# A change to a kernel

A Trainium2 kernel in raw Bass. Each change is traced through the code before it is run; then its result is given, and at the end why.

## The inputs

From the reference program:

~~~python
D_MODEL = 1024
BATCH = 1
SEQ = 256
DEPTH = 2
POOL_WIDTH = D_MODEL // 4
POOL_WINDOWS = (2, 4, 8, 16)
POOL_GROUPS = len(POOL_WINDOWS)
POOL_GROUP_DIM = POOL_WIDTH // POOL_GROUPS
CONV_WIDTH = D_MODEL // 4
CONV_K = 3
HEAD_DIM = 64
ATTN_HEADS = 8
ATTN_WIDTH = ATTN_HEADS * HEAD_DIM
ROPE_DIM = HEAD_DIM // 4
ROPE_THETA = 500000.0
MOBA_BLOCK = 256
MOBA_TOPK = 3
Q_CHUNK = 32
N_BRANCH = 3
IN_WIDTH = POOL_WIDTH + 3 * CONV_WIDTH + 3 * ATTN_WIDTH + N_BRANCH * D_MODEL
D_FF = -(-8 * D_MODEL // (3 * 256)) * 256
EPS = 1e-6
NEG = -1e30
POS_OFFSET_MAX = 1024
CHUNK = 64
Q_BLOCK = 128
MLA_HEADS = 8
DIFF_HEADS = 4
FOX_HEADS = 4
D_MIX = (MLA_HEADS + DIFF_HEADS + FOX_HEADS) * HEAD_DIM
MLA_Q_RANK = 384
MLA_KV_RANK = 256
MLA_NOPE = 64
MLA_ROPE = 32
MLA_V = HEAD_DIM
DIFF_QK = HEAD_DIM // 2
DIFF_V = HEAD_DIM
DIFF_ROT = DIFF_QK // 4
DIFF_W = DIFF_HEADS * HEAD_DIM
FOX_W = FOX_HEADS * HEAD_DIM
N_EXPERTS = 16
N_GROUPS = 4
GROUP_SIZE = N_EXPERTS // N_GROUPS
def setup_inputs(seed=0):
    out = dict(first_inputs(seed))
    for name, value in second_inputs(seed + 1).items():
        if name != "x":
            out[name + "_2"] = value
    return out
def setup_inputs(seed=0):
    import zlib
    import numpy as np
    out = dict(_drawn_inputs(seed))
    spreads = {}
    factors = {'q_norm_w': 4.896,
     'k_norm_w': 3.933,
     'mla_q_norm_g_2': 8.0,
     'mla_kv_norm_g_2': 6.269,
     'diff_lam_q1_2': 3.51,
     'diff_lam_k1_2': 6.007,
     'diff_subln_g_2': 2.831}
    for name, (base, spread) in spreads.items():
        noise = np.random.default_rng([zlib.crc32(name.encode()), seed]).standard_normal(out[name].shape)
        drawn = base * np.exp(spread * noise) if base else spread * noise
        out[name] = jnp.asarray(drawn.astype(out[name].dtype))
    for name, factor in factors.items():
        out[name] = (out[name] * factor).astype(out[name].dtype)
    return out
~~~

## The kernel

This version passes the check below. Parts that the changes do not touch are left out, as marked.

~~~python
from contextlib import ExitStack
import numpy as np
import concourse.bass as bass
from concourse import mybir
F32 = mybir.dt.float32
F32R = mybir.dt.float32r
I32 = mybir.dt.int32
ALU = mybir.AluOpType
ACT = mybir.ActivationFunctionType
AX = mybir.AxisListType
P = 128
T = 256
D = 1024
KD = D // P
NT = T // P
LAYERS = 2
COLS = 512
# ... lines 18 to 23 left out
ROT = 16
# ... lines 25 to 70 left out
IN2 = 2212
CQ, CKV, KR = 384, 256, 32
# ... lines 73 to 76 left out
NE, FE = 16, 512
ALPHA = (2 * LAYERS) ** 0.25
CAP = 64
# ... lines 80 to 91 left out
GROUP = 8
# ... lines 93 to 108 left out
    def __init__(self, sem, per, prime=0, per2=0):
        self.sem, self.per, self.prime, self.per2 = sem, per, prime, per2
    def at(self, l, k):
        return self.sem, l * self.per + (k + self.prime)
    def at2(self, l, k):
        return self.sem, l * self.per2 + (k + self.prime + LAYERS * self.per)
# ... lines 115 to 136 left out
def constants():
# ... lines 138 to 151 left out
    def rows(a):
        return np.ascontiguousarray(np.broadcast_to(a.reshape(-1), (P, a.size)))
    fold = (np.arange(P)[:, None] % 32 == np.arange(NE)[None, :]).astype(np.float32)
    return {"c_fold": fold, "c_ident": ident, "c_mask": mask, "c_mask2": mask2, "c_tri": tri, "c_count": count.reshape(P, 2 * T),
            "c_slot": rows(np.tile(np.arange(1, CAP + 1), 2).astype(np.float32)), "c_freq": rows(freq), "c_order": rows(order), "c_lam": rows(lam)}
def program(nc, A, out):
    with ExitStack() as top:
        def sb(name, shape, dt=F32, ctx=top):
            return ctx.enter_context(nc.sbuf_tensor(name, shape, dt))
        def sem(name):
            return top.enter_context(nc.semaphore(name))
        def counted(name, per, prime=0, per2=0):
            return Count(sem(name), per, prime, per2)
        gp = top.enter_context(nc.psum_tensor("gp", [P, 2, NT, COLS], F32))
        mp = top.enter_context(nc.psum_tensor("mp", [P, 4, COLS], F32))
        raw = sb("raw", [P, RAW, UNITS])
        halves = ExitStack()
        whi = sb("whi", [P, SPLIT, UNITS], F32R, ctx=halves)
        wlo = sb("wlo", [P, SPLIT, UNITS], F32R, ctx=halves)
        halves.close()
        raw_deep = sb("raw_deep", [P, 2 * SPLIT, UNITS])
        x = sb("x", [P, NT, D])
        turned = ExitStack()
        xt_hi = sb("xt_hi", [P, KD, T], F32R, ctx=turned)
        xt_lo = sb("xt_lo", [P, KD, T], F32R, ctx=turned)
        turned.close()
        xfs = ExitStack()
        xf = sb("xf", [P, KD, T], ctx=xfs)
        xfs.close()
        xg_first = sb("xg_first", [P, KD, GROUP * CAP])
# ... lines 182 to 199 left out
        one = ExitStack()
        acc = sb("acc", [P, 2, D], ctx=one)
        grow = sb("grow", [P, 2, D], ctx=one)
# ... lines 203 to 205 left out
        crows = sb("crows", [KD, P], ctx=one)
        cact = sb("cact", [P, KD], ctx=one)
        csig = sb("csig", [P, KD], ctx=one)
        qkw = sb("qkw", [P, LAYERS, 2, HD], ctx=one)
        poolw = sb("poolw", [P, LAYERS, 2, P], ctx=one)
        modc = sb("modc", [P, 6, KD], ctx=one)
        scol = sb("scol", [P, 2, KD], ctx=one)
        mix = ExitStack()
# ... lines 214 to 227 left out
        mix.close()
        ffn = ExitStack()
# ... lines 230 to 233 left out
        xn2 = sb("xn2", [P, NT, D], ctx=ffn)
        ffn.close()
        one.close()
        two = ExitStack()
        lnw = sb("lnw", [P, 2, D], ctx=two)
        mask2 = sb("mask2", [P, 3 * P], ctx=two)
        tri = sb("tri", [P, P], ctx=two)
        centred = ExitStack()
        cen = sb("cen", [P, NT, D], ctx=centred)
        centred.close()
        h_lo = sb("h_lo", [P, NT, D], F32R, ctx=two)
# ... lines 245 to 251 left out
        rw = sb("rw", [P, KD, 32], ctx=two)
# ... lines 253 to 255 left out
        cgc = sb("cgc", [P, CQ + CKV], ctx=two)
        subc = sb("subc", [P, HD], ctx=two)
        lamt = sb("lamt", [P, 2, DW], ctx=two)
        lame = sb("lame", [P, 2], ctx=two)
        nlam = sb("nlam", [P, 1], ctx=two)
# ... lines 261 to 267 stand in the diff
        rt1 = sb("rt1", [P, NT * MH * KR], ctx=latent)
        rt2 = sb("rt2", [P, NT * MH * KR], ctx=latent)
        latent.close()
        xg_second = sb("xg_second", [P, KD, GROUP * CAP], ctx=two)
# ... lines 272 to 282 left out
        gs = sb("gs", [P, 8], ctx=two)
        gr = sb("gr", [P, 8], ctx=two)
        den = sb("den", [P, NT], ctx=two)
        dg = sb("dg", [P, NT, NE], ctx=two)
# ... lines 287 to 292 stand in the diff
        km = sb("km", [P, NT, MH, MQ], ctx=heads)
        vm = sb("vm", [P, NT, MH, HD], ctx=heads)
        fq = sb("fq", [P, NT, FH, FW], ctx=heads)
        fk = sb("fk", [P, NT, FH, FW], ctx=heads)
        od = sb("od", [P, NT, DH * HD], ctx=heads)
        qkt = sb("qkt", [P, 2, 4 * P], ctx=heads)
        sc2 = sb("sc2", [P, 3, 3 * P], ctx=heads)
        pt2 = sb("pt2", [P, 3 * P], ctx=heads)
# ... lines 301 to 314 stand in the diff
        o = u[:, :, 0:COLS]
        stationary = {"xt": (xt_hi, xt_lo), "bt": (bt_hi, bt_lo), "at": (at_hi, at_lo)}
        landed = [counted(f"landed{i}", 16 * G_LAYER // RAW, 0, 16 * (S2_MOE // RAW + TURNS)) for i in range(RAW)]
        raw_read = [counted(f"raw_read{i}", G_LAYER // RAW, 1, S2_MOE // RAW + TURNS) for i in range(RAW)]
# ... lines 319 to 399 left out
        silu2_done = counted("silu2_done", 0, 0, NE)
        ab2_ready = counted("ab2_ready", 0, 0, NE)
        ab2_turned = counted("ab2_turned", 0, 0, NE)
        abt_taken = counted("abt_taken", 0, 0, NE)
# ... lines 404 to 407 left out
        y_taken = counted("y_taken", 0, 0, 4)
# ... lines 409 to 413 left out
        pick_ready = counted("pick_ready", 0, 0, NT * NE // GROUP)
        gathered = counted("gathered", 0, 0, 2 * KD)
        xg_dve = counted("xg_dve", 0, 0, KD // 2 + KD)
        xg_act = counted("xg_act", 0, 0, KD // 2)
        hh_ready = counted("hh_ready", 0, 0, 2)
# ... lines 419 to 424 stand in the diff
        ag_ready = counted("ag_ready", 0, 0, NE)
        yx_ready = counted("yx_ready", 0, 0, NE)
        y_done = counted("y_done", 0, 0, 1)
        out_done = sem("out_done")
# ... lines 429 to 433 left out
        def weights(item, l):
            kind, n = item
            if kind == "ada":
                vec, i = divmod(n % (6 * ADA), ADA)
                return A["w_ada"][(l + 1) % LAYERS if n >= 6 * ADA else l, 2 * P * i:2 * P * (i + 1), D * vec:D * (vec + 1)], 2, D
# ... lines 439 to 442 left out
            if n < S_BR + 2:
                return A[("p_pool", "p_conv")[n - S_BR]][l, :, :], 2, D
# ... lines 445 to 455 left out
            return A["w_down"][l, P * first:P * (first + units), :], units, D
        def weights2(s, l):
            if s < S2_UQ:
                j, h = divmod(s, 2)
                wide = min(COLS, IN2 - COLS * j)
# ... lines 461 to 468 left out
        def expert_weights(l, e, i):
            if i < 4:
                rows = A["exp_w_gate_2" if i % 2 == 0 else "exp_w_up_2"][l, e, 4 * P * (i // 2):4 * P * (i // 2 + 1), :]
                return rows.rearrange("(k p j) n -> p k (j n)", p=P, j=2)
# ... lines 473 to 490 left out
        def early(n):
            part = raw[:, n] if n < RAW else raw_deep[:, n - RAW]
            return parts_of(part, 2, D)
# ... lines 494 to 499 left out
        def job_operands(j):
            if j < MH:
                return qm[:, :, j, :], km[:, :, j, :], vm[:, :, j, :], MQ ** -0.5, mask2
            if j < MH + 2 * DH:
                i = j - MH
                return (pr[:, :, C_DQ + DW * i:C_DQ + DW * (i + 1)], pr[:, :, C_DK + DW * i:C_DK + DW * (i + 1)],
                        pr[:, :, C_DV + HD * (i // 2):C_DV + HD * (i // 2 + 1)], DW ** -0.5, mask2)
            i = j - MH - 2 * DH
            return fq[:, :, i, :], fk[:, :, i, :], pr[:, :, C_FV + HD * i:C_FV + HD * (i + 1)], HD ** -0.5, mask
        MOD_BANK = (0, 1, 0, 2, 0, 2)
        bank_gu, bank_y, bank_tr, bank_xg = gp[:, 0, 0, :], gp[:, 0, 1, :], gp[:, 1, 0, :], gp[:, 1, 1, :]
        small = bank_tr
        first_banks = (bank_xg, bank_tr, bank_y, bank_gu, bank_xg, bank_tr, bank_y, bank_xg)
        assert NE == 2 * GROUP and KD == GROUP and GROUP * CAP == COLS
        abt = sg2
# ... lines 515 to 579 left out
        def _(pool):
# ... lines 581 to 593 left out
            for l in range(LAYERS):
                pool.wait_ge(*x_final.at(l, 0))
                for i, vec in enumerate((2, 5)):
                    pool.dma_start(grow[:, i, :],
                                   A["b_ada"][l, D * vec:D * (vec + 1)].partition_broadcast(P)).then_inc(grow_in.sem, 16)
# ... lines 599 to 631 left out
        def _(act):
            for l in range(LAYERS):
                rows = ((A["b_ada"][l], PC_BADA, 48), (A["norm1_w"][l], PC_N1, KD), (A["norm2_w"][l], PC_N2, KD),
# ... lines 635 to 640 left out
            act.activation(csig[:, :], mp[:, 2, 0:KD], ACT.Sigmoid).then_inc(csig_ready, 1)
            act.wait_ge(x_in, 16)
            for l in range(LAYERS):
                def split(s, l=l):
# ... lines 645 to 648 left out
                    act.activation(slot(whi, s % SPLIT, units, cols), slot(raw, g % RAW, units, cols),
                                   ACT.Copy).then_inc(hi_done.sem, 1)
                def high_plain(bank, f, dst):
                    act.wait_ge(*tr_done.at(l, f))
                    act.activation(dst, chunks(mp[:, bank, :]), ACT.Copy).then_inc(ft_hi.sem, 1)
                def high(f, dst):
                    act.wait_ge(*ft_ready.at(l, ft_index(f) + 1))
                    act.activation(dst, chunks(ft[:, f % 2, :]), ACT.Copy).then_inc(ft_hi.sem, 1)
# ... lines 657 to 659 left out
                def normalise(xn, i):
                    for t in range(NT):
                        act.activation(xn[:, t, :], x[:, t, :], ACT.Square, accum_out=ssq[:, t:t + 1]).then_inc(sq_done.sem, 1)
                    root(i, NT)
                    act.wait_ge(*rr_ready.at(l, i + 1))
                    for t in range(NT):
                        act.activation(xn[:, t, :], x[:, t, :], ACT.Copy, scale=rr[:, t:t + 1]).then_inc(xn_ready.sem, 1)
                def take_w_in(j):
                    act.wait_ge(*w_used.at(l, JOB_END[j] + 1))
                    if j < 5:
                        act.activation(u[:, 0, COLS * j:COLS * (j + 1)], gp[:, j % 2, 0, :], ACT.Copy).then_inc(pair_free[j % 2].sem, 1)
                    else:
                        act.activation(gl[:, :, COLS * (j - 5):COLS * (j - 4)], gp[:, j % 2, :, :], ACT.Copy).then_inc(pair_free[j % 2].sem, 2)
# ... lines 673 to 681 left out
                for s in range(10):
# ... lines 683 to 688 left out
                    if s == 5:
                        act.wait_ge(*pair_free[0].at(l, 2))
                        act.wait_ge(*pair_free[1].at(l, 2))
                        for t in range(NT):
                            act.activation(gl[:, t, 0:D], u[:, t, 0:D], ACT.Square).then_inc(sq_done.sem, 1)
                    if s == 6:
                        root(1, 2 * NT * HEADS)
                for i in range(12):
# ... lines 697 to 699 left out
                    if i == 0:
                        act.wait_ge(*qkt_done.at(l, 1))
                        for b in range(4):
                            dst = (qt, kt)[b // 2][:, 2 * (b % 2):2 * (b % 2) + 2, :]
                            act.activation(dst, chunks(mp[:, b, :]), ACT.Copy).then_inc(qkt_taken.sem, 1)
                    if i == 1:
                        act.wait_ge(*pct_done.at(l, 1))
                        for b, dst in enumerate((pp[:, :, PAD:PAD + T], zp[:, :, PAD:PAD + T], bg[:, :, :])):
                            act.activation(dst, chunks(mp[:, b, :]), ACT.Copy).then_inc(pct_taken.sem, 1)
                    h = i - 2
                    if 0 <= h < HEADS:
                        act.wait_ge(*s_max.at(l, h + 1))
                        for t, (a, b) in enumerate(((0, P), (P, 3 * P))):
                            act.activation(sc[:, h % 2, a:b], sc[:, h % 2, a:b], ACT.Exp, bias=nmax[:, h % 2, t:t + 1],
                                           accum_out=rsum[:, h % 2, t:t + 1]).then_inc(e_done.sem, 1)
                    h = i - 3
                    if 0 <= h < HEADS:
                        act.wait_ge(*pt_done.at(l, h + 1))
                        act.activation(pt[:, :], mp[:, 2, 0:3 * P], ACT.Copy).then_inc(pt_taken.sem, 1)
# ... lines 719 to 737 left out
                for s in range(S_FF, S_DOWN):
# ... lines 739 to 741 left out
                    if r == 2:
# ... lines 743 to 748 left out
                        act.activation(sg[:, :, 0:wide], gp[:, q % 2, :, 0:wide], ACT.Silu).then_inc(silu_done.sem, 1)
# ... lines 750 to 761 left out
            for l in range(LAYERS):
                def split(s, l=l):
# ... lines 764 to 767 left out
                    act.activation(slot(whi, s % SPLIT, units, cols), parts_of(part, units, cols),
                                   ACT.Copy).then_inc(hi_done.sem, 1)
                def high(bank, f, dst, n=2):
                    act.wait_ge(*tr_done.at2(l, f + 1))
                    act.activation(dst, mp[:, bank, 0:T * n].rearrange("p (k t) -> p k t", k=n), ACT.Copy).then_inc(ft_hi.sem, 1)
# ... lines 773 to 775 left out
                def take(q, dst):
                    act.wait_ge(*w_used.at2(l, job2_end(q) + 1))
                    act.activation(dst, gp[:, q % 2, 0, 0:dst.shape[-1]], ACT.Copy).then_inc(pair_free[q % 2].sem, 1)
# ... lines 779 to 783 left out
                for s in range(S2_UQ):
                    split(s + 2)
                    if s % 2:
                        j = s // 2
                        take(j, pr[:, 0, COLS * j:min(COLS * (j + 1), IN2)])
                    if s == 3:
                        act.wait_ge(*pair_free[0].at2(l, 2))
                        act.wait_ge(*pair_free[1].at2(l, 2))
                        for t in range(NT):
                            act.activation(rt1[:, 0:CQ], pr[:, t, 0:CQ], ACT.Square, accum_out=lsum4[:, t:t + 1]).then_inc(mla_sq.sem, 1)
                            act.activation(rt2[:, 0:CKV], pr[:, t, CQ:CQ + CKV], ACT.Square, accum_out=lsum4[:, 2 + t:3 + t]).then_inc(mla_sq.sem, 1)
# ... lines 795 to 812 left out
                for i in range(AJ + 4):
                    if i < AJ:
                        act.wait_ge(*t2_done.at2(l, i + 1))
                        w = job_width(i)
                        act.activation(qkt[0:w, i % 2, :], mp[0:w, 0, :], ACT.Copy).then_inc(t2_taken.sem, 1)
                    j = i - 2
                    if 0 <= j < AJ:
# ... lines 820 to 822 left out
                        for t, (a, b) in enumerate(((0, P), (P, 3 * P))):
                            act.activation(sc2[:, j % 3, a:b], sc2[:, j % 3, a:b], ACT.Exp, bias=nmax2[:, j % 3, t:t + 1],
                                           accum_out=rsum2[:, j % 3, t:t + 1]).then_inc(e2_done.sem, 1)
                    j = i - 3
                    if 0 <= j < AJ:
                        act.wait_ge(*p2_done.at2(l, j + 1))
                        act.activation(pt2[:, :], mp[:, 2, 0:3 * P], ACT.Copy).then_inc(p2_taken.sem, 1)
# ... lines 830 to 835 left out
                for b in (1, 3):
                    act.wait_ge(*tr_done.at2(l, X2_H + b + 1))
                    act.activation(xf[:, 2 * b:2 * b + 2, :], chunks(mp[:, b, :]), ACT.Copy).then_inc(xf_act.sem, 1)
                act.wait_ge(*h_ready.at2(l, 2))
                for t in range(NT):
                    act.activation(h_hi[:, t, :], x[:, t, :], ACT.Copy).then_inc(hh_ready.sem, 1)
                act.wait_ge(*logits_done.at2(l, 1))
                act.activation(rsc[:, :, :], small[:, 0:NT * NE].rearrange("p (t n) -> p t n", t=NT), ACT.Sigmoid).then_inc(rsc_ready.sem, 1)
                def last_use(e, i):
                    _, _, read, before = ring2(unit_at(e, i))
# ... lines 846 to 859 stand in the diff
                        act.activation(xg[0][:, c, :], first_banks[c], ACT.Copy).then_inc(xg_act.sem, 1)
                    silu_x(0)
                    for e in range(1, NE):
                        take_turned(e - 1)
                        silu_x(e)
                        result(e - 1)
                    take_turned(NE - 1)
                    result(NE - 1)
                    for c in (silu2_done, abt_taken):
                        act.sem_inc(c.sem, NE)
# ... lines 870 to 879 stand in the diff
                dense = act.value_load(dense_i[0:1, 0:1], min_val=0, max_val=1)
                with act.If(dense == 0):
                    gathered_experts()
                with act.Else():
# ... lines 884 to 892 left out
        def _(dve):
# ... lines 894 to 901 left out
            def ada(n, g, l, lk):
# ... lines 903 to 906 left out
                w, a = slot(raw, g % RAW, 2, D), acc[:, vec % 2, :]
# ... lines 908 to 923 left out
            def split2(s, l):
# ... lines 925 to 927 left out
                dve.tensor_tensor(slot(wlo, s % SPLIT, units, cols), parts_of(part, units, cols),
                                  slot(whi, s % SPLIT, units, cols).bitcast(F32), ALU.subtract).then_inc(read.sem, 1)
            for l in range(LAYERS):
                def lk(ins):
                    link(ins, l * CHAIN)
                def angles():
# ... lines 934 to 944 left out
                    lk(dve.tensor_scalar(angk[:, :, :, :], angk[:, :, :, :], nearest, None, ALU.subtract))
# ... lines 946 to 984 left out
                def split(s, l=l):
# ... lines 986 to 988 left out
                    dve.tensor_tensor(slot(wlo, s % SPLIT, units, cols), slot(raw, g % RAW, units, cols),
                                      slot(whi, s % SPLIT, units, cols).bitcast(F32), ALU.subtract).then_inc(raw_read[g % RAW].sem, 1)
# ... lines 991 to 996 left out
                def take_mod(vec, l=l):
# ... lines 998 to 1003 left out
                    else:
                        src = gp[:, 0, vec, 0:KD] if l == 0 and vec < 2 else mp[:, MOD_BANK[vec], 0:KD]
                        dve.tensor_tensor(modc[:, vec, :], src, pcol[:, l, KD * vec:KD * (vec + 1)], ALU.add).then_inc(mod_taken.sem, 1)
                def norm_columns(i, vec, l=l):
                    dve.wait_ge(*mod_taken.at(l, vec + 2))
                    at = (PC_N1, PC_N2)[i]
                    lk(dve.scalar_tensor_tensor(out=scol[:, i, :], in0=modc[:, vec + 1, :], scalar=1.0,
                                                in1=pcol[:, l, at:at + KD], op0=ALU.add, op1=ALU.mult))
# ... lines 1012 to 1018 left out
                def row_norm(i):
                    dve.wait_ge(*sq_done.at(l, 2 * i + 2))
                    dve.tensor_scalar(rv[:, 0:NT], ssq[:, :], 1.0 / D, EPS, ALU.mult, ALU.add).then_inc(rv_ready.sem, 1)
                    rsqrt(i, NT)
                def low(f, hi, lo):
                    dve.wait_ge(*ft_hi.at(l, f + 1))
                    dve.tensor_tensor(lo, chunks(ft[:, f % 2, :]), hi.bitcast(F32), ALU.subtract).then_inc(ft_lo.sem, 1)
# ... lines 1026 to 1030 left out
                def lows(f0, n, dst, c0, bank0=0):
                    hi, lo = dst
                    for b in range(n):
                        c = c0 + 2 * b
                        dve.wait_ge(*ft_hi.at(l, f0 + b + 1))
                        dve.tensor_tensor(lo[:, c:c + 2, :], chunks(mp[:, bank0 + b, :]), hi[:, c:c + 2, :].bitcast(F32),
                                          ALU.subtract).then_inc(ft_lo.sem, 1)
# ... lines 1038 to 1056 left out
                def take_w_in(j):
                    dve.wait_ge(*w_used.at(l, JOB_END[j] + 1))
                    dve.tensor_copy(u[:, 1, COLS * j:COLS * (j + 1)], gp[:, j % 2, 1, :]).then_inc(pair_free[j % 2].sem, 1)
                def qk_norm_rope(stage):
                    qk = u[:, :, 0:2 * COLS].rearrange("p t (h d) -> p t h d", d=HD)
                    n = 2 * NT * HEADS
                    half = ROT // 2
# ... lines 1064 to 1133 left out
                def merge(b, n):
# ... lines 1135 to 1139 left out
                    dve.tensor_tensor(m if b == 0 else gate, gp[:, q % 2, :, :], gate, ALU.mult).then_inc(pair_free[q % 2].sem, 2)
# ... lines 1141 to 1145 left out
                def residual(q, n, i, tmp):
                    dve.wait_ge(*w_used.at(l, JOB_END[q] + 1))
                    gb = grow[:, i, COLS * n:COLS * (n + 1)].unsqueeze(1).broadcast_to((P, NT, COLS))
                    dve.tensor_tensor(tmp, gp[:, q % 2, :, :], gb, ALU.mult).then_inc(pair_free[q % 2].sem, 2)
# ... lines 1150 to 1231 left out
                for s in range(S_FF, S_DOWN):
# ... lines 1233 to 1239 left out
                    if r == 3:
# ... lines 1241 to 1243 left out
                        dve.tensor_tensor(ab[:, :, 0:wide], gp[:, q % 2, :, 0:wide], sg[:, :, 0:wide], ALU.mult).then_inc(ab_ready.sem, 1)
# ... lines 1245 to 1273 left out
            def layer_norm(src, roots, rows, lk, paired=False):
# ... lines 1275 to 1283 left out
                dve.wait_ge(*rows)
# ... lines 1285 to 1305 left out
            for l in range(LAYERS):
                def lk(ins):
                    link(ins, l * CHAIN2 + (base2 + CHAIN2))
                def spread(f0, units, dst):
                    hi, lo = dst
                    for b, n in enumerate(units):
                        c = 2 * b
                        dve.wait_ge(*ft_hi.at2(l, f0 + (b + 1)))
                        dve.tensor_tensor(lo[:, c:c + n, :], mp[:, b, 0:T * n].rearrange("p (k t) -> p k t", k=n),
                                          hi[:, c:c + n, :].bitcast(F32), ALU.subtract).then_inc(ft_lo.sem, 1)
# ... lines 1316 to 1361 left out
                lk(dve.tensor_tensor(fz[:, :, :], pr[:, :, C_FF:C_FF + FH], fbc[:, :].unsqueeze(1).broadcast_to((P, NT, FH)), ALU.add))
# ... lines 1363 to 1366 left out
                lk(dve.tensor_tensor(nlam[:, :], lame[:, 1:2], lame[:, 0:1], ALU.subtract))
                lk(dve.tensor_tensor(nlam[:, :], nlam[:, :], lami[:, :], ALU.subtract))
                dve.wait_ge(*fl_ready.at2(l, 1))
                lk(dve.tensor_scalar(fz[:, :, :], fz[:, :, :], 0.0, None, ALU.min))
                dve.tensor_tensor(fz[:, :, :], fz[:, :, :], fl[:, :, :], ALU.subtract).then_inc(logf_ready.sem, 1)
                for s in range(S2_UQ, S2_OUT):
# ... lines 1373 to 1377 left out
                    else:
                        for t in range(NT):
                            kv = gp[:, q % 2, t, :].rearrange("p (h d) -> p h d", h=4)
# ... lines 1381 to 1386 left out
                kr = pr[:, :, C_KR:C_KR + KR].unsqueeze(2)
# ... lines 1388 to 1390 left out
                for c in (C_DQ, C_DK):
                    rotate(pr[:, :, c:c + 2 * DH * DW].rearrange("p t (h d) -> p t h d", d=DW)[:, :, :, 0:DROT], 2, 2 * DH, DROT)
                dve.sem_inc(diff_ready.sem, 1)
                up = HD ** 0.5
                for dst, c in ((fq, C_FQ), (fk, C_FK)):
                    lk(dve.tensor_copy(dst[:, :, :, 0:HD], pr[:, :, c:c + FH * HD].rearrange("p t (h d) -> p t h d", d=HD)))
# ... lines 1397 to 1402 left out
                for i in range(AJ + 4):
                    j = i - 1
                    if 0 <= j < AJ:
                        scale, m = job_operands(j)[3:]
# ... lines 1407 to 1409 left out
                        lk(dve.scalar_tensor_tensor(out=sc2[:, j % 3, :], in0=mp[:, 1, 0:3 * P], scalar=scale,
# ... lines 1411 to 1442 left out
                for s in range(S2_OUT, S2_MOE):
                    if s + 2 < S2_MOE:
                        split2(s + 2, l)
                    if s % 2 == (S2_OUT + 1) % 2:
# ... lines 1447 to 1450 left out
                        dve.scalar_tensor_tensor(out=xs, in0=xs, scalar=ALPHA, in1=gp[:, q % 2, :, :], op0=ALU.mult, op1=ALU.add).then_inc(x2_sum.sem, 1)
# ... lines 1452 to 1458 left out
                def beats(dst, v):
# ... lines 1460 to 1464 left out
                    lk(dve.tensor_tensor(e_, vj, vi, ALU.is_gt))
# ... lines 1466 to 1472 left out
                for t in range(NT):
                    dve.wait_ge(*hh_ready.at2(l, t + 1))
                    dve.tensor_tensor(h_lo[:, t, :], x[:, t, :], h_hi[:, t, :].bitcast(F32), ALU.subtract).then_inc(hl_ready.sem, 1)
# ... lines 1476 to 1493 left out
                lk(dve.tensor_scalar(many[:, :], many[:, :], float(CAP), None, ALU.is_gt))
# ... lines 1495 to 1497 left out
                def select(group):
                    if group:
                        dve.wait_ge(*gathered.at2(l, KD * group))
                    shape = (P, GROUP, CAP)
                    for t in range(NT):
                        dve.tensor_tensor(pick[:, t, :].rearrange("p (r n) -> p r n", r=GROUP),
                                          slots[:, 0:CAP].unsqueeze(1).broadcast_to(shape),
                                          key[:, t, GROUP * group:GROUP * (group + 1)].unsqueeze(2).broadcast_to(shape),
                                          ALU.is_equal).then_inc(pick_ready.sem, 1)
                select(0)
                def select_gates(e):
                    if e:
                        dve.wait_ge(*ax_turned.at2(l, e))
                    for t in range(NT):
                        ins = dve.tensor_scalar(place[:, t, :], slots[:, :], key[:, t, e:e + 1], dg[:, t, e:e + 1],
                                                ALU.is_equal, ALU.mult)
                    ins.then_inc(place_ready.sem, 1)
                def take_tokens(group, c, bank):
                    dve.wait_ge(*gathered.at2(l, KD * group + c + 1))
                    dve.tensor_copy(xg[group][:, c, :], bank).then_inc(xg_dve.sem, 1)
                def gate_up(e):
# ... lines 1519 to 1534 stand in the diff
                        for j in range(2):
                            ins = dve.scalar_tensor_tensor(out=by_pairs(cen[:, t, :], j), in0=in_pairs(x[:, t, :], j), scalar=ALPHA,
                                                           in1=by_pairs(y, j), op0=ALU.mult, op1=ALU.add)
                            ins.then_inc(y_taken.sem, 1)
                    dve.wait_ge(*y_taken.at2(l, 4))
# ... lines 1540 to 1544 left out
                def every_expert():
# ... lines 1546 to 1554 left out
                    with dve.Fori(0, NE) as e:
                        dve.wait_ge(*silu2_done.at2(l, e + 1))
                        for t in range(NT):
                            ins = dve.scalar_tensor_tensor(out=ab2[:, t, :], in0=gp[:, 1, t, :], scalar=dg[:, t, bass.ds(e, 1)],
                                                           in1=sg2[:, t, :], op0=ALU.mult, op1=ALU.mult)
# ... lines 1560 to 1562 left out
                        ins.then_inc(ab2_ready.sem, 1)
                        dve.wait_ge(*down_done.at2(l, e + 1))
                        for n in range(2):
                            ys = cen[:, :, COLS * n:COLS * (n + 1)]
# ... lines 1567 to 1573 stand in the diff
                dense = dve.value_load(dense_i[0:1, 0:1], min_val=0, max_val=1)
                with dve.If(dense == 0):
                    gathered_experts()
                with dve.Else():
# ... lines 1578 to 1583 left out
        def _(pe):
# ... lines 1585 to 1590 left out
            pe.transpose(mp[:, 2, 0:KD], crows[:, :], ident[0:KD, 0:KD]).then_inc(c_turned, 1)
# ... lines 1592 to 1594 left out
            def sum_mod(vec, l):
# ... lines 1596 to 1600 left out
                else:
                    bank = gp[:, 0, vec, :] if l == 0 and vec < 2 else mp[:, MOD_BANK[vec % 6], :]
                    for c in range(KD):
                        mm = pe.matmul(bank[:, c:c + 1], a[:, P * c:P * (c + 1)], ones[:, 0:1], start=True, stop=True)
                mm.then_inc(acc_read.sem, 1)
            for l in range(LAYERS):
                def product(s):
# ... lines 1608 to 1611 left out
                    for q, c0, wide, parts, first, last, name in group_jobs(s):
# ... lines 1613 to 1615 left out
                        for t in range(NT):
                            ts = slice(P * t, P * (t + 1))
                            for n, (unit, chunk) in enumerate(parts):
                                for m, (a, w) in enumerate(((a_hi, w_hi), (a_hi, w_lo), (a_lo, w_hi))):
                                    mm = pe.matmul(gp[:, q % 2, t, 0:wide], a[:, chunk, ts], w[:, unit, c0:c0 + wide],
# ... lines 1621 to 1647 left out
                def scores(h):
                    if h >= 2:
                        pe.wait_ge(*s_max.at(l, h - 1))
                    r, c = slice(HD * (h % 2), HD * (h % 2) + HD), h // 2
# ... lines 1652 to 1749 left out
            for l in range(LAYERS):
                def multiply(s, q, units, cols, chunk0, src, first, last):
# ... lines 1752 to 1757 left out
                    for t in range(NT):
                        ts = slice(P * t, P * (t + 1))
                        for unit in range(units):
                            for m, (a, w) in enumerate(((a_hi, w_hi), (a_hi, w_lo), (a_lo, w_hi))):
                                mm = pe.matmul(gp[:, q % 2, t, 0:cols], a[:, chunk0 + unit, ts], w[:, unit, :],
# ... lines 1763 to 1788 left out
                for b in range(3):
                    turn(b, pr, 2 * P * b, 2 if b < 2 else 1).then_inc(tr_done.sem, 1)
# ... lines 1791 to 1862 left out
                for c in range(KD):
# ... lines 1864 to 1878 left out
                def gather(group, c, bank):
                    if c == 0:
                        pe.wait_ge(*pick_ready.at2(l, NT * (group + 1)))
                    for t in range(NT):
                        for h in (h_hi, h_lo):
                            mm = pe.matmul(bank, h[:, t, P * c:P * (c + 1)], pick[:, t, :],
                                           start=t == 0 and h is h_hi, stop=t == 1 and h is h_lo)
                    mm.then_inc(gathered.sem, 1)
                def side_by_side(e, i, a, chunk0, column0, order, bank, first, last):
# ... lines 1888 to 1892 left out
                    for c in range(4):
                        for n, (w, read) in enumerate(units):
                            columns = slice(CAP * order[n], CAP * (order[n] + 1))
                            mm = pe.matmul(bank[columns, :], a[:, chunk0 + c, column0:column0 + CAP], w[:, c, :],
# ... lines 1897 to 1899 left out
                def gate_up(e, half):
                    side_by_side(e, 2 * half, xg[e // GROUP], 4 * half, CAP * (e % GROUP), (1, 0), bank_gu, half == 0, half == 1)
                def down(e):
                    pe.wait_ge(*ag_ready.at2(l, e + 1))
                    for i in range(4, 6):
                        part, there, read, before = ring2(unit_at(e, i))
                        pe.wait_ge(*there.at2(l, 16 * (before + 1)))
                        w = parts_of(part, 2, D)
                        for c in range(2):
                            chunk = 2 * (i - 4) + c
                            for n in range(2):
                                mm = pe.matmul(bank_y[CAP * n:CAP * (n + 1), :], ag[:, CAP * chunk:CAP * (chunk + 1)], w[:, c, COLS * n:COLS * (n + 1)],
                                               start=chunk == 0, stop=chunk == 3)
                        mm.then_inc(read.sem, 1)
                def turn_gathered(e):
                    pe.wait_ge(*ax_ready.at2(l, e + 1))
                    pe.wait_ge(*place_ready.at2(l, e + 1))
                    for t in range(NT):
                        pe.transpose(bank_tr[:, T + P * t:T + P * (t + 1)], place[:, t, :], ident[:, :])
                    for c in range(4):
# ... lines 1920 to 1931 stand in the diff
                        pe.wait_ge(*xg_act.at2(l, 2 * half + 2))
                        pe.wait_ge(*xg_dve.at2(l, 2 * half + 2))
                    if e == GROUP:
                        pe.wait_ge(*xg_dve.at2(l, 4 * half + 8))
                def next_group(e):
                    if e < KD:
                        pe.wait_ge(*xg_dve.at2(l, KD // 2 + e))
                        gather(1, e, bank_xg)
                def gathered_experts():
                    pe.wait_ge(*hl_ready.at2(l, NT))
                    for c in range(KD):
                        if c >= 4:
                            before = first_banks[:c].index(first_banks[c]) if c < 7 else 4
                            taken = xg_act if before % 2 else xg_dve
                            pe.wait_ge(*taken.at2(l, before // 2 + 1))
                        gather(0, c, first_banks[c])
                    for half in range(2):
                        tokens_ready(0, half)
                        gate_up(0, half)
                    next_group(0)
                    for e in range(1, NE):
                        tokens_ready(e, 0)
                        pe.wait_ge(*ax_ready.at2(l, e))
# ... lines 1955 to 1968 left out
                def every_expert():
                    for e in range(NE):
                        pe.wait_ge(*y_added.at2(l, e + 1))
                        for i in range(6):
                            if i == 4:
                                pe.wait_ge(*ab2_ready.at2(l, e + 1))
                                for k in range(4):
                                    for t in range(NT):
                                        mm = pe.transpose(mp[:, k // 2, T * (k % 2) + P * t:T * (k % 2) + P * (t + 1)], ab2[:, t, P * k:P * (k + 1)], ident[:, :])
                                mm.then_inc(ab2_turned.sem, 1)
                                pe.wait_ge(*abt_taken.at2(l, e + 1))
                            part, there, read, before = ring2(unit_at(e, i))
                            pe.wait_ge(*there.at2(l, 16 * (before + 1)))
                            if i < 4:
                                w = parts_of(part, 4, COLS)
                                for t in range(NT):
                                    for c in range(4):
                                        mm = pe.matmul(gp[:, i % 2, t, :], xf[:, 4 * (i // 2) + c, P * t:P * (t + 1)], w[:, c, :],
                                                       start=c == 0 and i < 2, stop=c == 3 and i >= 2)
                            else:
                                w = parts_of(part, 2, D)
                                for t in range(NT):
                                    for c in range(2):
                                        for n in range(2):
                                            mm = pe.matmul(gp[:, n, t, :], abt[:, i - 4, T * c + P * t:T * c + P * (t + 1)], w[:, c, COLS * n:COLS * (n + 1)],
# ... lines 1994 to 2001 left out
                    for c, n in ((gathered, 2 * KD), (ax_turned, NE), (y_done, 1)):
# ... lines 2003 to 2015 left out
def kernel(**inputs):
# ... lines 2017 to 2024 left out
    for name, a in arrays.items():
        A[name.removeprefix("in_")] = nc.dram_tensor(name, a.shape, mybir.dt.from_np(a.dtype), kind="ExternalInput").ap()
    out = nc.dram_tensor("out_0", (1, T, D), F32, kind="ExternalOutput").ap()
    program(nc, A, out)
    return run_bass_kernel_spmd(nc, [arrays], core_ids=[0]).results[0]["out_0"]
~~~

## The check

Each version is built for the chip and then run in the instruction-level simulator with its race detector on. The run must end, and the outputs must be finite and agree with the reference within bounds. A version can fail by a data race, a semaphore race, a deadlock, NaN or inf, wrong values, a read of memory that it has not written, or a refusal by the build. The simulator fills memory that was never written with NaN and refuses most reads of bytes that still belong to an earlier tile.

## Change 1, to the kernel above

~~~diff
--- before.py
+++ after.py
@@ -261,7 +261,22 @@
         lamq = sb("lamq", [P, 4, DW], ctx=two)
         lami = sb("lami", [P, 1], ctx=two)
         fbc = sb("fbc", [P, FH], ctx=two)
-        pr = sb("pr", [P, NT, IN2], ctx=two)
+        mixed = ExitStack()
+        pr = sb("pr", [P, NT, IN2], ctx=mixed)
+        mixed.close()
+        every = ExitStack()
+        sg2 = sb("sg2", [P, NT, COLS], ctx=every)
+        ab2 = sb("ab2", [P, NT, COLS], ctx=every)
+        every.close()
+        yx_hi = sb("yx_hi", [P, COLS], F32R, ctx=two)
+        yx_lo = sb("yx_lo", [P, COLS], F32R, ctx=two)
+        back = sb("back", [P, T], F32R, ctx=two)
+        pick = sb("pick", [P, NT, GROUP * CAP], F32R, ctx=two)
+        ag = sb("ag", [P, 4 * CAP], ctx=two)
+        gx = sb("gx", [CAP, COLS], ctx=two)
+        ax = sb("ax", [CAP, COLS], ctx=two)
+        place = sb("place", [P, NT, 2 * CAP], ctx=two)
+        back_gates = sb("back_gates", [P, NT * IN2 - 6 * COLS - 3 * T], ctx=two)
         latent = ExitStack()
         mt_hi = sb("mt_hi", [P, 6, T], F32R, ctx=latent)
         mt_lo = sb("mt_lo", [P, 6, T], F32R, ctx=latent)
@@ -287,6 +302,7 @@
         slots = sb("slots", [P, 2 * CAP], ctx=two)
         key = sb("key", [P, NT, NE], ctx=two)
         many = sb("many", [P, 1], ctx=two)
+        gate_of = sb("gate_of", [P, 1], ctx=two)
         dense_i = sb("dense_i", [P, 1], I32, ctx=two)
         heads = ExitStack()
         qm = sb("qm", [P, NT, MH, MQ], ctx=heads)
@@ -301,14 +317,8 @@
         heads.close()
         raw_more = sb("raw_more", [P, RAW, UNITS], ctx=two)
         h_hi = sb("h_hi", [P, NT, D], F32R, ctx=two)
-        pick = sb("pick", [P, NT, GROUP * CAP], F32R, ctx=two)
         two.close()
-        sg2, ab2 = pr[:, :, 0:COLS], pr[:, :, COLS:2 * COLS]
-        ag, yx = pr[:, 0, COLS:COLS + 4 * CAP], pr[:, 0, D:D + COLS]
-        gx, ax = pr[0:CAP, 1, 0:COLS], pr[0:CAP, 1, COLS:D]
-        place = pr[:, :, D + COLS:D + COLS + 2 * CAP]
         xg = (xg_first, xg_second)
-        back = cgc[:, 0:T]
         oa = cen
         xn1 = gl[:, :, 0:D]
         merged = u[:, :, 3 * COLS:5 * COLS]
@@ -419,6 +429,8 @@
         hl_ready = counted("hl_ready", 0, 0, 2)
         silux = counted("silux", 0, 0, NE)
         ax_ready = counted("ax_ready", 0, 0, NE)
+        yl_ready = counted("yl_ready", 0, 0, NE)
+        gate_ready = counted("gate_ready", 0, 0, NE)
         place_ready = counted("place_ready", 0, 0, NE)
         ax_turned = counted("ax_turned", 0, 0, NE)
         back_ready = counted("back_ready", 0, 0, NE)
@@ -846,14 +858,15 @@
                     return read.at2(l, before + 1)
                 def take_turned(e):
                     act.wait_ge(*ax_turned.at2(l, e + 1))
-                    act.activation(back, bank_tr[:, T:2 * T], ACT.Copy).then_inc(back_ready.sem, 1)
-                    act.activation(ag, bank_tr[:, 0:T], ACT.Copy).then_inc(ag_ready.sem, 1)
+                    act.activation(ag[:, :], bank_tr[:, 0:T], ACT.Copy).then_inc(ag_ready.sem, 1)
+                    act.activation(back_gates[:, 0:T], bank_tr[:, T:2 * T], ACT.Copy, accum_out=gate_of[:, :]).then_inc(gate_ready.sem, 1)
                 def silu_x(e):
                     act.wait_ge(*last_use(e, 3))
-                    act.activation(gx, bank_gu[CAP:2 * CAP, :], ACT.Silu).then_inc(silux.sem, 1)
+                    act.activation(gx[:, :], bank_gu[CAP:2 * CAP, :], ACT.Silu).then_inc(silux.sem, 1)
                 def result(e):
                     act.wait_ge(*last_use(e, 5))
-                    act.activation(yx, bank_y, ACT.Copy).then_inc(yx_ready.sem, 1)
+                    act.wait_ge(*gate_ready.at2(l, e + 1))
+                    act.activation(yx_hi[:, :], bank_y, ACT.Copy, scale=gate_of[:, :]).then_inc(yx_ready.sem, 1)
                 def gathered_experts():
                     for c in range(1, KD, 2):
                         act.wait_ge(*gathered.at2(l, c + 1))
@@ -870,10 +883,10 @@
                 def every_expert():
                     with act.Fori(0, NE) as e:
                         act.wait_ge(*gu_done.at2(l, e + 1))
-                        act.activation(sg2, gp[:, 0, :, :], ACT.Silu).then_inc(silu2_done.sem, 1)
+                        act.activation(sg2[:, :, :], gp[:, 0, :, :], ACT.Silu).then_inc(silu2_done.sem, 1)
                         act.wait_ge(*ab2_turned.at2(l, e + 1))
-                        act.activation(abt, mp[:, 0:2, :], ACT.Copy).then_inc(abt_taken.sem, 1)
-                    for c, n in ((silux, NE), (back_ready, NE), (ag_ready, NE), (yx_ready, NE), (xg_act, KD // 2)):
+                        act.activation(abt[:, :, :], mp[:, 0:2, :], ACT.Copy).then_inc(abt_taken.sem, 1)
+                    for c, n in ((silux, NE), (gate_ready, NE), (ag_ready, NE), (yx_ready, NE), (xg_act, KD // 2)):
                         act.sem_inc(c.sem, n)
                 act.wait_ge(*flag_ready.at2(l, 1))
                 act.sem_inc(loads, 1)
@@ -1519,16 +1532,29 @@
                     _, _, read, before = ring2(unit_at(e, 3))
                     dve.wait_ge(*read.at2(l, before + 1))
                     dve.wait_ge(*silux.at2(l, e + 1))
-                    dve.tensor_tensor(ax, gx, bank_gu[0:CAP, :], ALU.mult).then_inc(ax_ready.sem, 1)
+                    dve.tensor_tensor(ax[:, :], gx[:, :], bank_gu[0:CAP, :], ALU.mult).then_inc(ax_ready.sem, 1)
+                def way_back(e):
+                    dve.wait_ge(*gate_ready.at2(l, e + 1))
+                    dve.tensor_scalar(back[:, :], back_gates[:, 0:T], 0.0, None, ALU.is_gt).then_inc(back_ready.sem, 1)
+                def low_result(e):
+                    dve.wait_ge(*yx_ready.at2(l, e + 1))
+                    dve.scalar_tensor_tensor(out=yx_lo[:, :], in0=bank_y, scalar=gate_of[:, :], in1=yx_hi[:, :].bitcast(F32),
+                                             op0=ALU.mult, op1=ALU.subtract).then_inc(yl_ready.sem, 1)
                 def gathered_experts():
                     for c in range(0, KD, 2):
                         take_tokens(0, c, first_banks[c])
                     select(1)
                     for e in range(NE):
+                        if e:
+                            way_back(e - 1)
                         select_gates(e)
                         gate_up(e)
                         if e < KD:
                             take_tokens(1, e, bank_xg)
+                        if e:
+                            low_result(e - 1)
+                    way_back(NE - 1)
+                    low_result(NE - 1)
                     dve.wait_ge(*y_done.at2(l, 1))
                     for t in range(NT):
                         y = mp[:, 2 * t:2 * t + 2, :].rearrange("p a n -> p (a n)")
@@ -1567,7 +1593,7 @@
                             dve.tensor_tensor(ys, ys, gp[:, n, :, :], ALU.add).then_inc(y_halves.sem, 1)
                         dve.wait_ge(*y_halves.at2(l, e * 2 + 2))
                         dve.sem_inc(y_added.sem, 1)
-                    for c, n in ((pick_ready, NT * (NE // GROUP - 1)), (xg_dve, KD // 2 + KD), (ax_ready, NE), (place_ready, NE), (y_taken, 4)):
+                    for c, n in ((pick_ready, NT * (NE // GROUP - 1)), (xg_dve, KD // 2 + KD), (ax_ready, NE), (place_ready, NE), (back_ready, NE), (yl_ready, NE), (y_taken, 4)):
                         dve.sem_inc(c.sem, n)
                 dve.wait_ge(*flag_ready.at2(l, 1))
                 dve.sem_inc(loads, 1)
@@ -1920,12 +1946,14 @@
                         mm = pe.transpose(bank_tr[:, CAP * c:CAP * (c + 1)], ax[:, P * c:P * (c + 1)], ident[0:CAP, 0:CAP])
                     mm.then_inc(ax_turned.sem, 1)
                 def scatter(e):
-                    pe.wait_ge(*yx_ready.at2(l, e + 1))
                     pe.wait_ge(*back_ready.at2(l, e + 1))
+                    pe.wait_ge(*yl_ready.at2(l, e + 1))
                     for t in range(NT):
-                        for half in range(2):
-                            rows = slice(CAP * half, CAP * (half + 1))
-                            mm = pe.matmul(mp[:, 2 * t + half, :], back[rows, P * t:P * (t + 1)], yx[rows, :], start=e == 0, stop=e == NE - 1)
+                        for y in (yx_hi, yx_lo):
+                            for half in range(2):
+                                rows = slice(CAP * half, CAP * (half + 1))
+                                mm = pe.matmul(mp[:, 2 * t + half, :], back[rows, P * t:P * (t + 1)], y[rows, :],
+                                               start=e == 0 and y is yx_hi, stop=e == NE - 1 and y is yx_lo)
                     return mm
                 def tokens_ready(e, half):
                     if e == 0:
~~~

### Trace

1. Hunks in order.
- Tensors: `pr` moves into a closed stack `mixed`. `sg2`/`ab2` become tensors in `every`, also closed. `yx_hi`, `yx_lo`, `back`, `pick`, `ag`, `gx`, `ax`, `place`, `back_gates` are allocated in `two` from the same offset.
- `gate_of` [P,1] is new; `pick` leaves its place after `h_hi`; the `pr` slices and the `cgc` alias go.
- Semaphores: `yl_ready` and `gate_ready` are added, NE each.
- ACT: `take_turned` writes `ag` first, then `back_gates` with `accum_out=gate_of`. `result` scales by `gate_of` into `yx_hi`. The dense increments change.
- DVE: `way_back` and `low_result` are added and placed in the loop; dense increments for `back_ready` and `yl_ready`.
- PE: `scatter` waits `back_ready` and `yl_ready`, and does eight F32R matmuls per expert.

2. Space. `pr` is 2·2212 = 4424 words. The replacements are 512+512+256+1024+256+512+512+256 = 3840 words. `back_gates` is 4424−3072−768 = 584, and 3840+584 = 4424. Offsets after it are unchanged until `gate_of`, while `pick` gives up 4096 bytes per partition at the end. `[:, 0:T]` needs 256 of the 584 words.

3. What does the overlay share? `yx_hi` is words 0–511, `yx_lo` 512–1023, `back` 1024–1279, `pick` 1280–2303; `sg2` is 0–1023 and `ab2` 1024–2047. `select(0)` writes `pick` on either branch, so on the dense branch `ab2` lands on part of it. Both writers are DVE, and PE reads `pick` only in `gather`, which the printed dense path never calls. The dense `ab2` write also sits behind `silu2_done`. The Trainium skill's Vector engine page says a next op normally does not start until the pipe empties, with exceptions when an instruction is not held, so this is not proof, but no stale value is read.

4. Is `pr` still being read when `select(0)` writes `pick`? Attention reads of `pr` feed the out projection, whose result DVE takes at `x2_sum`, and `select(0)` follows on DVE after the normalised rows and the router. Layer 1 overwrites `pr` only after `w_used`, set by PE products that follow the layer 0 gathers and depend on its result. That is ordered.

5. Values. `place[:, t, :]` holds the gate where `slots == key`, with slots 1..64 tiled twice. Transposed, partition s of `bank_tr[:, T:2*T]` has at most one nonzero over 256 tokens, so the sum in `gate_of[s]` is that gate, and 0 for an empty slot. `is_gt` 0 gives the 0/1 matrix, provided gates are positive; the scores come from `ACT.Sigmoid`, but the normalisation lines are left out. `yx_hi + yx_lo` is gate·y split in two, and 0/1 is exact in F32R. The product equals the old back·yx.

6. Legality. `low_result` has one PSUM input, an SBUF input and an SBUF pointer scalar. F32R outputs come from ACT and DVE as `hi`/`lo` already do. Both matmul operands are F32R. `scale` as a column appears in `normalise`, and `accum_out` without clearing on `ssq`. Start is set only for e = 0 with `yx_hi`; the `yx_lo` matmul then accumulates in the same bank. Row half 0 always goes to bank 2t and half 1 to 2t+1, so two row tiles never share a bank.

7. Is `back_gates` or `gate_of` overwritten early? ACT's `take_turned(e-1)` waits `ax_turned` = e, which needs `ax_ready` = e from DVE `gate_up(e-1)`. In DVE trip e−1, `way_back(e-2)` precedes that, so `back_gates` is safe. But `low_result(e-2)`, which reads `gate_of`, comes after `gate_up(e-1)`. What orders it?

8. The PE loop body is left out. In the earlier, passing version `take_turned(e-1)` wrote the single `back` behind only `ax_turned` = e, while `scatter(e-2)` read it. For that to be race-free, `scatter(e-2)` has to precede the last transpose of `turn_gathered(e-1)` on PE, whose matmuls start and complete in program order by the skill's Tensor engine page. `scatter(e-2)` now waits `yl_ready` = e−1, so `low_result(e-2)` is done before `ax_turned` = e. Example e = 2: `yl_ready` ≥ 1, then `ax_turned` 2, then `gate_of` for expert 1 is written.

9. The same chain covers `bank_y`. `down(e-1)` waits `ag_ready` = e, which comes after `ax_turned` = e, so after `low_result(e-2)`. `low_result` itself waits `yx_ready`, so ACT and DVE do not meet in that bank.

10. Swapped order in `take_turned`: `ag_ready` no longer covers the read of `bank_tr[:, T:2*T]`. The next `turn_gathered(e)` follows `scatter(e-1)`, which waits `back_ready` = e, behind `gate_ready` = e. That closes it.

11. Other reuse. `back` is rewritten by `way_back(e-1)` behind `gate_ready` = e, which implies `scatter(e-2)`. `yx_hi` is rewritten after `last_use(e-1, 5)`, after `down(e-1)`. `yx_lo` follows `yx_ready`. ACT reads `gate_of` after its own `gate_ready` wait.

12. Deadlock? `scatter(e-1)` needs `low_result(e-1)` in DVE trip e, behind `gate_up(e)` and `take_tokens(1, e)`. PE must therefore issue `gate_up(e)` and `next_group(e)` before `scatter(e-1)`. If `scatter` sits in trip e+1, the printed `ax_ready` wait at its head agrees. The body is unseen, and a scatter ahead of `next_group(e)` would hang; the prologue does `gate_up(0)` then `next_group(0)`, which suits the safe order. The tail calls `way_back(15)` and `low_result(15)`, giving 16 each.

13. Counts: `gate_ready` 16 by ACT and `back_ready`, `yl_ready` 16 by DVE on both branches, matching `counted(..., NE)`.

14. Weighing: no printed line yields a fault. The riskiest new access is `low_result` reading `gate_of` and `bank_y` after `gate_up`; `pe.wait_ge(*yl_ready.at2(l, e + 1))`, with the PE order inferred, closes it. The remaining risk is the unseen PE order. The forecast is a pass.

Verdict before the run: it passes the check (chance of passing: 82 in 100).

### Result

The version passed the check. It also gave the right result on a Trainium2 chip.

## Why change 1 passed

A near version failed with a data race:

~~~text
PsumBankConflict: PSUM bank conflict (core 0): Activation READ(gp) and the earlier DVE READ(gp) both use PSUM bank 2, partitions 0-31, and nothing orders them: the earlier instruction is DVE instruction #916 and engine Activation is only synchronized with DVE instructions through #914.
Prior Instruction I-4742 : DVE TensorScalarPtr wait:S[ax_turned]>=1 out=[dt.float32r@back_set:[[256, 128], [1, 256]]] in=[dt.float32@gp_set+1280:[[2048, 128], [1, 256]], 0] op0=AluOpType.is_gt reverse0=False op1=AluOpType.bypass reverse1=False apply_transpose=False is_tensor_scalar_addr=False is_scalar_tensor_tensor=False is_tensor_tensor_scan=False negate_second_output=False  update:S[back_ready]++1
[cut]
~~~

From that version to this one:

~~~diff
--- before.py
+++ after.py
@@ -1535,6 +1535,6 @@
                     dve.tensor_tensor(ax[:, :], gx[:, :], bank_gu[0:CAP, :], ALU.mult).then_inc(ax_ready.sem, 1)
                 def way_back(e):
-                    dve.wait_ge(*ax_turned.at2(l, e + 1))
-                    dve.tensor_scalar(back[:, :], bank_tr[:, T:2 * T], 0.0, None, ALU.is_gt).then_inc(back_ready.sem, 1)
+                    dve.wait_ge(*gate_ready.at2(l, e + 1))
+                    dve.tensor_scalar(back[:, :], back_gates[:, 0:T], 0.0, None, ALU.is_gt).then_inc(back_ready.sem, 1)
                 def low_result(e):
                     dve.wait_ge(*yx_ready.at2(l, e + 1))
~~~

The easiest break is ScalarE and VectorE reading `bank_tr` at once. `bank_tr` is `gp[:, 1, 0, :]`, the third bank of `gp`: the message's bank 2. After `ax_turned`, ACT reads both halves in `take_turned`, into `ag` and into `back_gates` with the sum in `gate_of`.

DVE also needs the second half, to build the 0/1 matrix. Here `way_back` takes it from the SBUF copy, `back_gates[:, 0:T]`, behind `dve.wait_ge(*gate_ready.at2(l, e + 1))`. DVE therefore reads nothing in that bank at this point.

The near version waited only on `ax_turned` and read `bank_tr[:, T:2 * T]`. Its prior instruction I-4742 is exactly that: `gp_set+1280` is 2·512 + 256, the wait is `ax_turned>=1`, the update `back_ready`. PE's increment released both engines, and neither waited for the other. The Activation partner is not named; likely it is one of the two reads in `take_turned(0)`.

The deciding rule comes from the message and from the Trainium skill's PSUM page: two engines may not access one bank and quadrant together, reads against reads included, even on disjoint columns. That page records wrong data from such reads on trn2. The near version on a chip: not run.

The trace in hindsight. The forecast was right, though no step named the decisive point, that `way_back` no longer reads `bank_tr` beside ACT. Step 10 checked that bank only against PE's rewrite; step 11 used "behind `gate_ready` = e" only for the reuse of `back`. Step 9 applied the two-engine rule to `bank_y`.

Recounted: 3840 + 584 = 4424 words, eight matmuls per expert, and a count of sixteen for each of the three semaphores on either branch.

Steps 8 and 12 rested on the unprinted PE loop body, step 4 on unprinted attention and router lines, step 5 on unprinted gate normalisation. The pass settles, for this input in the simulator, that the PE order neither hangs nor races and that the outputs agree with the reference within the bounds. The chip result was also right.

To carry over. When a change adds a VectorE reader for data that ScalarE also takes from a PSUM bank, check that a wait orders the two engines with each other, or that one reads an SBUF copy. A shared wait on the PE producer orders neither reader after the other.
